# Gated delta rule, windowed attention and feed-forward block over 512 tokens

A Trainium2 kernel in raw Bass, and a series of changes to it. Each change is traced through the code, then its result is given.

The kernel normalises 16 meta and 512 sequence tokens and projects them with streamed weight blocks split into high and low parts. It then runs a chunked gated delta rule next to windowed attention, mixes the two and applies a feed-forward network. In the delta rule, each chunk and head group `g` inverts a unit triangular matrix level by level: `g` builds `XT` from level 0, `i` transposes it into `X`, and for each further level `y` and `z` form the correction that DVE subtracts and, below the last level, `x` refreshes the transpose, until `p` multiplies by the inverse. `plan` puts the stages of `delta_order` into one list, in which the PE fills PSUM banks and ACT and DVE empty them. Each bank has a `filled` and a `taken` semaphore, and `bank_uses` numbers the uses of each bank, so that `wait_free`, `wait_filled` and `wait_taken` compare a semaphore with a use's number.

## The inputs

The reference program's inputs, by name, type and shape:

~~~text
x: float32 [1, 512, 1024]
meta: float32 [16, 1024]
ln_in_g: float32 [1024]
ln_in_b: float32 [1024]
w_in: float32 [1, 1024, 7696]
b_in: float32 [1, 7696]
attn_sinks: float32 [1, 16]
conv_w: float32 [1, 4, 3072]
a_log: float32 [1, 8]
dt_bias: float32 [1, 8]
gdn_norm_g: float32 [1, 128]
w_branch_a: float32 [1, 1024, 1024]
w_branch_b: float32 [1, 1024, 1024]
w_out: float32 [1, 1024, 1024]
b_out: float32 [1, 1024]
ln1_g: float32 [1, 1024]
ln1_b: float32 [1, 1024]
w_ffn_in: float32 [1, 1024, 5632]
w_ffn_out: float32 [1, 2816, 1024]
ln2_g: float32 [1, 1024]
ln2_b: float32 [1, 1024]
~~~

## The kernel

This version passes the check below. Parts that the changes do not touch are left out, as marked.

~~~python
from contextlib import ExitStack
import numpy as np
import concourse.bass as bass
from concourse import mybir
F32 = mybir.dt.float32
F32R = mybir.dt.float32r
ALU = mybir.AluOpType
ACT = mybir.ActivationFunctionType
AX_X = mybir.AxisListType.X
P = 128
D = 1024
KT = D // P
SEQ = 512
META = 16
NT = META + SEQ
HALF = NT // 2
TT = SEQ // P
ATT_CHUNK = 64
NAC = SEQ // ATT_CHUNK
WIN = 2 * ATT_CHUNK
A_HEADS, A_KV, DH = 16, 4, 64
GH, DK = 8, 128
CONV_K = 4
FFN = -(-8 * D // (3 * 256)) * 256
FT = FFN // P
ALPHA = 2.0 ** 0.25
NORMS = TT + 1
LATE = 3
RING = 3
B_GDN = 0
B_BA = 3 * GH
B_Z = B_BA + 1
B_SIDE = B_Z + GH
SIDE_AKV = 4
SIDE_AQ = SIDE_AKV + KT
SIDE = SIDE_AQ + 2 * KT
B_BB = B_SIDE + SIDE
B_BA2 = B_BB + KT
B_OUT = B_BA2 + KT
B_F1 = B_OUT + KT
B_F2 = B_F1 + 2 * FT
NBLOCKS = B_F2 + FT
C_IDENT, C_INCL, C_GT, C_ONES, C_LEVEL = 0, 1, 2, 3, 4
LEVELS = 7
NCONST = C_LEVEL + LEVELS
COL_BIAS = 0
NBIAS = B_BB
COL_CONV = NBIAS
COL_NORM = COL_CONV + 3 * GH * CONV_K
COL_SINK = COL_NORM + 1
NCOLS = COL_SINK + 8
R_LNIN, R_BOUT, R_LN1, R_LN2, NROWS = 0, 2, 3, 5, 7
S_BIAS, S_ALOG, S_DT, NSHORT = 0, 16, 24, 32
LN_EPS, NORM_EPS = 1e-5, 1e-6
def chunk_of(n):
    return (0, META) if n == 0 else (META + P * (n - 1), P)
INPUT_TILES = [0, 1, TT, *range(2, TT)]
def token_span(i):
    t = INPUT_TILES[i]
    return (0, META) if t == TT else (META + P * t, P)
def on_vector(i):
    return i == 1 or i >= 4 and i % 2 == 0
def levels_of(n):
    return META.bit_length() - 1 if n == 0 else LEVELS
def bank_uses():
    use, count = {}, [0] * 8
    def add(bank, *key):
        use[key] = (bank, count[bank])
        count[bank] += 1
# ... lines 70 to 72 left out
    add(5, "decays")
    for stage, n, g in delta_order():
        add(4 + g + 2 * WHICH_BANK[stage[0]], stage, n, g)
    for j in range(4):
        add(4 + j, "values", j)
    for a in range(NUNITS):
        add(4 + a % 2, "scores", a)
        add(6 + a % 2, "turn", a)
        if a % 2:
            add(1 + 2 * (a // 2 % 2), "pv", a // 2)
    for t in range(TT):
        add(4 + t, "out", 0, t)
    for t in range(TT):
        add(t, "out", 1, t)
    for t in range(TT):
        add(4 + 2 * (t % 2), "h1T", t)
    for half in range(2):
        for t in range(TT):
            add(t + 4 * (1 - half), "ffn", half, t)
    return use
def filled_before(use, key):
    bank, count = use[key]
    return count - sum(1 for k, (b, c) in use.items()
                       if b == bank and c < count and k[0] in ("out", "ffn") and k[2] == TT - 1)
WHICH_BANK = {"k": 0, "q": 1, "v": 0, "d": 1, "g": 0, "w": 1, "i": 0, "y": 1, "z": 0, "x": 1,
              "s": 0, "p": 1, "r": 0, "o": 1, "t": 0, "f": 1}
OUTPUTS_AFTER = "y2"
def delta_order():
    order = []
    for n in range(TT + 1):
        stages = ["k"] + ["q"] * (n > 0) + ["v", "d", "g"] + ["w"] * (n > 0) + ["i"]
        last = levels_of(n) - 1
        for level in range(1, last + 1):
            stages += [f"y{level}", f"z{level}"] + [f"x{level}"] * (level < last)
        stages += ["s"] * (n > 0) + ["p"] + ["r", "o"] * (n > 0) + ["t"] * (n < TT)
        for stage in stages:
            order += [(stage, n, g) for g in range(2)]
            if stage == OUTPUTS_AFTER and n > 1:
                order += [("f", n - 1, g) for g in range(2)]
    return order + [("f", TT, g) for g in range(2)]
BEHIND = {("t", 1): 18, ("d", 1): 10, ("w", 1): 5, ("i", 0): 8, ("i", 1): 8}
TAIL_BLOCKS = 2
HEAD_BLOCKS = 4
ATT_LAG = 3
def plan():
    todo = [("block", b) for b in range(B_SIDE)]
    todo.insert(B_Z + 2, ("logits",))
    todo.insert(B_Z + 6, ("decays",))
    side = [(b, k) for b in range(B_SIDE, B_BB) for k in range(KT)]
    def step(side, count):
        for _ in range(min(count, len(side))):
            b, k = side.pop(0)
            todo.append(("side", b, k))
            if k == KT - 1:
                todo.append(("sideend", b))
    order = delta_order()
    spread = len(side) - TAIL_BLOCKS * KT
    shares = np.cumsum([0] + [BEHIND.get((stage, g), 2) for stage, n, g in order])
    for m, (stage, n, g) in enumerate(order):
        if (stage, n, g) == ("f", TT, 0):
            step(side, len(side) - KT)
        todo.append(("delta", stage, n, g))
        step(side, int(spread * shares[m + 1] // shares[-1] - spread * shares[m] // shares[-1]))
    step(side, len(side))
    todo.append(("reload",))
# ... lines 138 to 145 left out
NUNITS = NAC * 4
def unit(a):
    return a // 4, a // 2 % 2, a % 2
def build(nc, x, meta, wstream, consts, cols, rows, short, out):
    with ExitStack() as ctx:
        place = {}
        def sb(name, shape, offset, dt=F32):
            place[name] = offset
            return nc.alloc_sbuf_tensor_at(name, shape, dt, offset=offset)
        class Region:
            def __init__(self, at, end):
                self.at, self.end = at, end
            def __call__(self, name, shape, dt=F32):
                t = sb(name, shape, self.at, dt)
                self.at += -(-4 * int(np.prod(shape[1:])) // 32) * 32
                assert self.at <= self.end, (name, self.at, self.end)
                return t
        def sem(name):
            return ctx.enter_context(nc.semaphore(name))
        KB = 1024
        BASE = 2 * KB
# ... lines 167 to 201 left out
        RINGS = BASE + 10 * KB
# ... lines 203 to 206 left out
        H = RINGS + 36 * KB
        h = sb("h", [P, TT, D], H)
        HT = H + 16 * KB
# ... lines 210 to 235 left out
        U = at_work("U", [P, 2, 4, P])
        UL = [at_work(f"UL{i}", [P, 2, 4, P]) for i in range(2)]
        AT = at_work("AT", [P, 2, 4, P])
        XT = at_work("XT", [P, 2, 4, P])
        X = at_work("X", [P, 2, 4, P])
        Y = at_work("Y", [P, 2, 4, P])
# ... lines 242 to 272 left out
        ps = ctx.enter_context(nc.psum_tensor("ps", [P, 8, 512], F32))
        k_windows = nc.dram_tensor("k_windows", (P, 2, NAC, META + WIN), F32).ap()
        v_rows = nc.dram_tensor("v_rows", (P, 2, NT), F32).ap()
        q_rows = nc.dram_tensor("q_rows", (P, NAC, KT, ATT_CHUNK), F32).ap()
        gates = nc.dram_tensor("gates", (2 * KT, P, SEQ), F32).ap()
# ... lines 278 to 332 left out
        steps = plan()
        use = bank_uses()
        def levels_before(n):
            return sum(levels_of(m) for m in range(n))
        def tile_index(b):
            return b if b < B_OUT else b - KT
        def slot_of(b):
            return tile_index(b) % 2, tile_index(b) // 2
        def wait_free(eng, *key):
            bank, before = use[key]
            if before:
                eng.wait_ge(taken[bank], before)
        def wait_filled(eng, *key):
            eng.wait_ge(filled[use[key][0]], filled_before(use, key) + 1)
        def wait_taken(eng, *key):
            bank, before = use[key]
            eng.wait_ge(taken[bank], before + 1)
        def heads(t, g, c, w):
            return t[:c, g, :, :w]
        def bank4(key, c, w):
            return ps[:c, use[key][0], :].rearrange("p (h t) -> p h t", h=4)[:, :, :w]
        def over_heads(i, c):
            return cst[:c, i, :c].unsqueeze(1).to_broadcast([c, 4, c])
        def per_head(t, c, w):
            return t.unsqueeze(2).to_broadcast([c, 4, w])
        def norm_tile(i):
            if i <= TT:
                t = INPUT_TILES[i]
                if t == TT:
                    return xin[:META, i, :], hmeta[:, :], META, lnrow
                return xin[:, i, :], h[:, t, :], P, lnrow
            if i <= 2 * TT:
                t = i - TT - 1
                return h[:, t, :], h[:, t, :], P, orow[:, 1:3, :]
            t = i - 2 * TT - 1
            return res[:, t, :], res[:, t, :], P, frow
        def normed_before(i):
            return sum(on_vector(m) == on_vector(i) for m in range(i))
        def wait_normed(eng, i):
            eng.wait_ge(normed_by_vector if on_vector(i) else normed_by_pool, normed_before(i) + 1)
        def stored_before(j):
            return sum(16 * (4 if i < 2 else 1) for i in range(j % 3, min(j, SIDE), 3))
        def window_of(c):
            return META + ATT_CHUNK * max(c - 1, 0), ATT_CHUNK if c == 0 else WIN
        def pair_view(bank):
            return ps[:, bank:bank + 2, :].rearrange("p b (k t) -> p (b k) t", t=P)
        block = ctx.enter_context(nc.Block())
        @block.sync
        def _(sp):
            def load_x(i):
                t = INPUT_TILES[i]
                src = x[P * t:P * (t + 1), :] if t < TT else meta
                sp.dma_start(xin[:src.shape[0], i, :], src).then_inc(x_landed[i], 16)
            for i in range(3):
# ... lines 387 to 410 left out
        def _(pe):
            ident = cst[:, C_IDENT, :]
            def tile_step(b, k, inh, inl, first):
# ... lines 414 to 426 left out
                if k == KT - 1:
                    mm.then_inc(w_used, 1)
            def tile_part(b, part, ks, inh, inl, n, bank, col0):
                slot, before = slot_of(b)
# ... lines 431 to 439 left out
                if part == 1 and ks[-1] == KT - 1:
                    mm.then_inc(w_used, 1)
            def projection_step(b, k):
                narrow = b > B_BA and not B_SIDE <= b < B_SIDE + SIDE_AKV
                tile_step(b, k, hTh, hTl, META if narrow else 0)
# ... lines 445 to 455 left out
            def turn_tile(i, key, src, c):
                wait_normed(pe, i)
                wait_free(pe, *key)
                bank = use[key][0]
                for k in range(KT):
                    mm = nc.tensor.transpose(ps[:, bank + k // 4, (k % 4) * P:(k % 4) * P + c],
                                             src[:, k * P:(k + 1) * P], ident[:c, :c])
                mm.then_inc(filled[bank], 1)
            def turn_logits():
                slot, before = slot_of(B_BA)
                pe.wait_ge(freed[slot], before + 1)
                for n in range(TT + 1):
                    t0 = chunk_of(n)[0]
                    mm = nc.tensor.transpose(ps[:, 4, n * 16:n * 16 + 16], ba_cols[:, t0:t0 + P], ident[:16, :16])
                mm.then_inc(filled[4], 1)
            def decays():
                pe.wait_ge(const_landed, 3 * 16)
                pe.wait_ge(prep, 4)
                for n in range(TT + 1):
                    c = chunk_of(n)[1]
                    for m, mat in enumerate((C_INCL, C_GT, C_ONES)):
                        at = (3 * n + m) * GH
                        mm = nc.tensor.matmul(ps[:, 5, at:at + GH], cst[:c, mat, :], la[:c, n, :],
                                              start=(n == 0 and m == 0), stop=(n == TT and m == 2),
                                              skip_group_check=True)
                mm.then_inc(filled[5], 1)
            def delta(stage, n, g):
                t0, c = chunk_of(n)
                key = (stage, n, g)
                bank = use[key][0]
                last = levels_of(n) - 1
                if key == ("k", 0, 0):
                    pe.wait_ge(silu_done, 3 * GH)
                wait_free(pe, *key)
                toks = slice(t0, t0 + c)
                kind, level = stage[0], int(stage[1:] or 0)
                if kind == "d":
                    pe.wait_ge(tri_ready, 2 * n + g + 1)
                    nc.tensor.matmul(bank4(key, c, c), cst[:c, C_GT, :c], heads(tri_la, g, c, c),
                                     start=True, stop=True).then_inc(filled[bank], 1)
                    return
                if kind == "i":
                    pe.wait_ge(xt_ready[g], n + 1)
                elif kind == "y":
                    pe.wait_ge(level_ready[g], levels_before(n) + level + 1)
                    wait_taken(pe, "i" if level == 1 else f"x{level - 1}", n, g)
                elif kind == "z":
                    wait_taken(pe, f"y{level}", n, g)
                elif kind == "x":
                    wait_taken(pe, f"z{level}", n, g)
                elif kind == "s" or kind == "r":
                    wait_taken(pe, "t", n - 1, g)
                elif kind == "p":
                    wait_taken(pe, f"z{last}", n, g)
                    if n:
                        pe.wait_ge(r_ready[g], n)
                    else:
                        wait_taken(pe, "v", n, g)
                elif kind == "o":
                    wait_taken(pe, "p", n, g)
                    wait_taken(pe, "w", n, g)
                elif kind == "t":
                    pe.wait_ge(vdec_ready[g], n + 1)
                    wait_taken(pe, "k", n, g)
                elif kind == "f":
                    pe.wait_ge(o_ready[g], n)
                for j in range(4):
                    head = 4 * g + j
                    wide = ps[:c, bank, j * P:(j + 1) * P]
                    square = ps[:c, bank, j * P:j * P + c]
                    full = ps[:, bank, j * P:(j + 1) * P]
                    if kind in "kqv":
                        mm = nc.tensor.transpose(wide, {"k": kr, "q": qr, "v": vr}[kind][:, head, toks], ident)
                    elif kind in "ix":
                        mm = nc.tensor.transpose(square, XT[:c, g, j, :c], ident[:c, :c])
                    elif kind == "f":
                        mm = nc.tensor.transpose(full, oraw[:, g, j, :], ident)
                    else:
                        dst, lhs, rhs = {
                            "g": (square, kr[:, head, toks], kr[:, head, toks]),
                            "w": (square, kr[:, head, toks], qr[:, head, toks]),
                            "y": (square, UL[level % 2][:c, g, j, :c], X[:c, g, j, :c]),
                            "z": (square, Y[:c, g, j, :c], XT[:c, g, j, :c]),
                            "s": (wide, kr[:, head, toks], state[:, head, :]),
                            "p": (wide, XT[:c, g, j, :c], vtok[:c, g, j, :]),
                            "r": (wide, qr[:, head, toks], state[:, head, :]),
                            "o": (wide, AT[:c, g, j, :c], vnew[:c, g, j, :]),
                            "t": (full, ktok[:c, g, j, :], vdec[:c, g, j, :]),
                        }[kind]
                        mm = nc.tensor.matmul(dst, lhs, rhs, start=True, stop=True)
                mm.then_inc(filled[bank], 1)
            def values():
                pe.wait_ge(av_loaded, 16)
                for j in range(4):
                    wait_free(pe, "values", j)
                    for m in range(4):
                        pr, w = divmod(4 * j + m, NAC)
                        rows_ = META if w == NAC - 1 else WIN
                        t0 = 0 if w == NAC - 1 else META + ATT_CHUNK * w
                        mm = nc.tensor.transpose(ps[:rows_, 4 + j, m * P:(m + 1) * P],
                                                 avT[:, pr, t0:t0 + rows_], ident)
                    mm.then_inc(filled[4 + j], 1)
            def scores(a):
                c, pr, e = unit(a)
# ... lines 560 to 564 left out
                for ip in range(2):
                    q = aqT[part, c, 4 * pr + 2 * ip:4 * pr + 2 * ip + 2, :].rearrange("p i t -> p (i t)")
                    at = ip * (META + WIN)
                    bank = 4 + a % 2
                    mm = nc.tensor.matmul(ps[:, bank, at:at + META + w], q, kwin[part, pr, c, 0:META + w],
                                          start=(ip == 0), stop=(ip == 1), skip_group_check=True)
                mm.then_inc(filled[bank], 1)
            def turn_probs(a):
                w = window_of(unit(a)[0])[1]
                wait_free(pe, "turn", a)
                pe.wait_ge(prob_ready, a + 1)
                bank, s = 6 + a % 2, a % 4
                for ip in range(2):
                    nc.tensor.transpose(ps[:w, bank, ip * P:(ip + 1) * P], prob[:, s, ip, META:META + w], ident)
                    mm = nc.tensor.transpose(ps[:META, bank, (2 + ip) * P:(3 + ip) * P], prob[:, s, ip, 0:META], ident)
                mm.then_inc(filled[bank], 1)
            def weighted_values(a):
                c, pr, e = unit(a)
# ... lines 583 to 594 left out
                if e:
                    mm.then_inc(filled[bank], 1)
            def output_blocks(first, name, half, blocks, acth, actl, act_ready):
                early = blocks - (LATE if half else 0)
                order = [(kb, t) for kb in range(early) for t in range(TT)]
                order += [(kb, t) for t in range(TT) for kb in range(early, blocks)]
                for kb, t in order:
# ... lines 602 to 617 left out
                    if t == TT - 1:
                        mm.then_inc(w_used, 1)
                    elif kb == blocks - 1:
                        mm.then_inc(filled[bank], 1)
            pe.wait_ge(ident_landed, 16)
            def turn_input(i):
                _, src, c, _ = norm_tile(i)
                turn_tile(i, ("hT", i), src, c)
            def first_part(b, part, ks):
                tile_part(b, part, ks, hTh, hTl, HALF, 2 * b + part, 0)
# ... lines 628 to 669 left out
            def turn_h1(t):
                turn_tile(TT + 1 + t, ("h1T", t), h[:, t, :], P)
            def ffn_part(b, part, ks):
                tile_part(b, part, ks, h1h, h1l, 2 * P, 2 * slot_of(b)[0], 2 * P * part)
# ... lines 674 to 693 left out
        def _(act):
            own = [0]
            def step(ins):
                own[0] += 1
                ins.then_inc(act_step, 1)
                act.wait_ge(act_step, own[0])
            def split_hi(b):
                if b >= NBLOCKS:
                    return
                act.wait_ge(w_landed[b % RING], 16 * (b // RING + 1))
                if b >= RING:
                    act.wait_ge(w_used, b - RING + 1)
                nc.scalar.activation(whi[:, b % RING, :], wst[:, b % RING, :], ACT.Copy).then_inc(w_hi, 1)
            def scale_tile(i):
                _, dst, c, _ = norm_tile(i)
                act.wait_ge(gained, i + 1)
                act.wait_ge(rstd_ready, i + 1)
                m = i % NORMS
                nc.scalar.activation(dst, dst, ACT.Identity, scale=rstd[:c, m:m + 1]).then_inc(scaled, 1)
            def hi_of_tile(key, dst, at, c):
                wait_filled(act, *key)
                src = pair_view(use[key][0])[:, :, :c]
                nc.scalar.activation(dst[:, :, at:at + c], src, ACT.Copy).then_inc(hT_hi, 1)
            def projection(b):
                slot, before = slot_of(b)
# ... lines 719 to 727 left out
                elif b == B_BA:
                    dst = ba_cols[:, :].rearrange("p (j t) -> p j t", j=2)
                    nc.scalar.activation(dst, wide[:16], ACT.Copy).then_inc(freed[slot], 1)
                else:
                    nc.scalar.activation(sz[:, b - B_Z, :], narrow, ACT.Silu, bias=bias).then_inc(freed[slot], 1)
            def silu_of_conv(b):
                act.wait_ge(conv_done, b + 1)
                dst = (kr, vr, qr)[b // GH][:, b % GH, :]
                nc.scalar.activation(dst, cacc[:, b % 2, :], ACT.Silu).then_inc(silu_done, 1)
            def log_decay_terms():
                act.wait_ge(prep, 2)
                step(nc.scalar.activation(soft[:], soft[:], ACT.Exp, scale=-1.0))
                step(nc.scalar.activation(soft[:], soft[:], ACT.Ln, bias=1.0))
                step(nc.scalar.activation(neg_a[:], srt[:, S_ALOG:S_ALOG + GH], ACT.Exp))
                nc.scalar.activation(beta[:], logits[:, :, 0:GH], ACT.Tanh, scale=0.5).then_inc(prep_act, 1)
            def decays():
                wait_filled(act, "decays")
                src = ps[:, 5, 0:3 * GH * (TT + 1)].rearrange("p (n m h) -> p n m h", m=3, h=GH)
                nc.scalar.activation(eg[:], src, ACT.Exp).then_inc(taken[5], 1)
            def delta(stage, n, g):
                c = chunk_of(n)[1]
                key = (stage, n, g)
                bank = use[key][0]
                kind = stage[0]
                if kind == "k":
                    wait_filled(act, *key)
                    nc.scalar.activation(heads(ktok, g, c, P), bank4(key, c, P), ACT.Copy)
                    if n > 1:
                        act.wait_ge(oss_ready[g], n - 1)
                    nc.scalar.activation(heads(ksq, g, c, P), bank4(key, c, P), ACT.Square).then_inc(taken[bank], 1)
                elif kind == "q":
                    wait_filled(act, *key)
                    nc.scalar.activation(heads(qsq, g, c, P), bank4(key, c, P), ACT.Square).then_inc(taken[bank], 1)
                elif kind == "d":
                    wait_filled(act, *key)
                    if n > 2:
                        act.wait_ge(yl_ready[g], n - 2)
                    nc.scalar.activation(heads(dec, g, c, c), bank4(key, c, c), ACT.Exp).then_inc(taken[bank], 1)
                elif kind in "ixy":
                    wait_filled(act, *key)
                    dst = Y if kind == "y" else X
                    nc.scalar.activation(heads(dst, g, c, c), bank4(key, c, c), ACT.Copy).then_inc(taken[bank], 1)
                elif kind == "f":
                    wait_taken(act, *key)
                    t0 = chunk_of(n)[0]
                    nc.scalar.activation(yh[:, 4 * g:4 * g + 4, t0:t0 + P], youT[:, g], ACT.Copy).then_inc(yh_ready[g], 1)
            def store_side(j):
                if j < SIDE_AQ:
                    slot, before = slot_of(B_SIDE + j)
                    act.wait_ge(freed[slot], before + 1)
                else:
                    act.wait_ge(side_ready, j - SIDE_AQ + 1)
                src, stored = side[:, j % 3, :], side_stored[j % 3]
                frames = src[:, META:]
                if j < 2:
                    behind = frames[:, 0:SEQ - ATT_CHUNK].rearrange("p (c t) -> p c t", t=ATT_CHUNK)
                    own_ = frames[:, ATT_CHUNK:].rearrange("p (c t) -> p c t", t=ATT_CHUNK)
                    to = k_windows[:, j]
                    act.dma_start(to[:, :, 0:META],
                                  src[:, 0:META].unsqueeze(1).to_broadcast([P, NAC, META])).then_inc(stored, 16)
                    act.dma_start(to[:, 0, META:], frames[:, 0:WIN]).then_inc(stored, 16)
                    act.dma_start(to[:, 1:, META:META + ATT_CHUNK], behind).then_inc(stored, 16)
                    act.dma_start(to[:, 1:, META + ATT_CHUNK:], own_).then_inc(stored, 16)
                elif j < SIDE_AKV:
                    act.dma_start(v_rows[:, j - 2, :], src).then_inc(stored, 16)
                elif j < SIDE_AQ:
                    chunks = src[:, 0:SEQ].rearrange("p (c t) -> p c t", t=ATT_CHUNK)
                    act.dma_start(q_rows[:, :, j - SIDE_AKV, :], chunks).then_inc(stored, 16)
                else:
                    act.dma_start(gates[j - SIDE_AQ], src[:, 0:SEQ]).then_inc(stored, 16)
            def side_tile(b):
# ... lines 799 to 816 left out
            def load_gate(m):
                act.dma_start(gate[:, m % 2, :], gates[m]).then_inc(gate_loaded[m % 2], 16)
# ... lines 819 to 831 left out
            def values():
                for j in range(4):
# ... lines 834 to 838 left out
                    if w0:
                        ins = nc.scalar.activation(vmeta[:, pr, :], ps[:META, 4 + j, 3 * P:4 * P], ACT.Copy)
                    ins.then_inc(taken[4 + j], 1)
            def attention(a):
                b = a - ATT_LAG
                if 0 <= b < NUNITS:
# ... lines 845 to 848 left out
                    nc.scalar.activation(pT[:w, b % 2], src[:w, 0:2], ACT.Copy)
                    nc.scalar.activation(pTm[:, b % 2], src[:META, 2:4], ACT.Copy).then_inc(taken[bank], 1)
                if a < NUNITS:
                    w = META + window_of(unit(a)[0])[1]
# ... lines 853 to 861 left out
                    act.wait_ge(sink_ready, a + 1)
                    nc.scalar.activation(sink_exp[:, s, :], sink_arg[:, s, :], ACT.Exp).then_inc(taken[4 + s], 1)
                b = a - ATT_LAG - 1
                if 0 <= b < NUNITS and b % 2:
# ... lines 866 to 869 left out
                    nc.scalar.activation(yah[:, 4 * pr:4 * pr + 4, ATT_CHUNK * c:ATT_CHUNK * (c + 1)], src,
                                         ACT.Copy).then_inc(ya_hi, 1)
            def next_gate(m):
                if m + 2 < 2 * KT:
                    slot, before = slot_of(B_BB + m)
                    act.wait_ge(freed[slot], before + 1)
                    load_gate(m + 2)
            def merged_hi(m):
                act.wait_ge(merged_ready, m + 1)
                nc.scalar.activation(mgh[:, m, :], merged[:, m, :], ACT.Copy).then_inc(mg_hi, 1)
            scale_tile(0)
            scale_tile(2)
# ... lines 882 to 933 left out
            for f in range(FT):
# ... lines 935 to 941 left out
                act.wait_ge(freed[up], upbefore + 1)
                nc.scalar.activation(hidh[:, f, :], hid[:, f % 2, :], ACT.Copy).then_inc(hid_hi, 1)
                if f == 0:
                    act.dma_start(frow[:], rows[R_LN2:R_LN2 + 2, :].partition_broadcast(P)).then_inc(rows_landed, 16)
# ... lines 946 to 950 left out
        def _(dve):
            own = [0]
            def step(ins):
                own[0] += 1
                ins.then_inc(dve_step, 1)
                dve.wait_ge(dve_step, own[0])
            def tell(ins, semaphore, value):
                ins.then_inc(semaphore, 1)
                dve.wait_ge(semaphore, value)
            def take(ins, *key):
                bank, before = use[key]
                tell(ins, taken[bank], before + 1)
            def free_slot(ins, b):
                slot, before = slot_of(b)
                tell(ins, freed[slot], before + 1)
            def half_stats(i, j):
                src, _, c, _ = norm_tile(i)
                step(nc.vector.bn_stats(st6[:c, i % NORMS, j, :], src[:, 512 * j:512 * (j + 1)]))
            def variance(i):
                _, _, c, _ = norm_tile(i)
                m = i % NORMS
                step(nc.vector.bn_aggr(mv[:c, m, :], st6[:c, m, :, :]))
                tell(nc.vector.tensor_scalar(var_eps[:c, m:m + 1], mv[:c, m, 1:2], LN_EPS, None, ALU.add),
                     var_ready, i + 1)
            def gain_tile(i):
                src, dst, c, rows_ = norm_tile(i)
                mean = mv[:c, i % NORMS, 0:1]
                tell(nc.vector.scalar_tensor_tensor(out=dst, in0=src, scalar=mean, in1=rows_[:c, 0, :],
                                                    op0=ALU.subtract, op1=ALU.mult), gained, i + 1)
            def finish_tile(i):
                _, dst, c, rows_ = norm_tile(i)
                dve.wait_ge(rstd_ready, i + 1)
                m = i % NORMS
                tell(nc.vector.scalar_tensor_tensor(out=dst, in0=dst, scalar=rstd[:c, m:m + 1], in1=rows_[:c, 1, :],
                                                    op0=ALU.mult, op1=ALU.add), normed_by_vector, normed_before(i) + 1)
            def lo_of_tile(key, hi, lo, at, c, n):
                dve.wait_ge(hT_hi, n + 1)
                src = pair_view(use[key][0])[:, :, :c]
                s = slice(at, at + c)
                ins = nc.vector.tensor_tensor(lo[:, :, s], src, hi[:, :, s].bitcast(F32), ALU.subtract)
                bank, before = use[key]
                ins.then_inc(taken[bank], 1)
                dve.wait_ge(taken[bank], before + 1)
            def convolve(b):
                slot, before = slot_of(b)
# ... lines 996 to 1027 left out
            def delta(stage, n, g):
# ... lines 1029 to 1033 left out
                if kind == "k":
# ... lines 1035 to 1042 left out
                    step(nc.vector.reciprocal(rk2[:c, g, :], kss[:c, g, :]))
                    step(tt(rho[:c, g, :], rk2[:c, g, :], beta[:c, n, hs], ALU.mult))
                elif kind == "q":
                    wait_taken(dve, *key)
                    step(nc.vector.tensor_reduce(qss[:c, g, :], heads(qsq, g, c, P), AX_X, ALU.add))
                    tell(nc.vector.tensor_scalar(qss[:c, g, :], qss[:c, g, :], NORM_EPS, None, ALU.add),
                         qss_ready[g], n)
                elif kind == "v":
                    wait_filled(dve, *key)
                    dve.wait_ge(knorm_ready[g], n + 1)
                    take(tt(heads(vtok, g, c, P), bank4(key, c, P), per_head(knorm[:c, g, :], c, P), ALU.mult), *key)
                elif kind == "g":
                    wait_filled(dve, *key)
                    take(tt(heads(U, g, c, c), bank4(key, c, c), heads(dec, g, c, c), ALU.mult), *key)
                    step(tt(heads(U, g, c, c), heads(U, g, c, c), per_head(rho[:c, g, :], c, c), ALU.mult))
                    mask_level(n, g, c, 0)
                    tell(tt(heads(XT, g, c, c), over_heads(C_IDENT, c), heads(UL[0], g, c, c), ALU.subtract),
                         xt_ready[g], n + 1)
                elif kind == "w":
                    wait_filled(dve, *key)
                    take(tt(heads(AT, g, c, c), bank4(key, c, c), heads(dec, g, c, c), ALU.mult), *key)
                elif kind == "d":
                    wait_taken(dve, *key)
                    step(tt(heads(dec, g, c, c), heads(dec, g, c, c), over_heads(C_INCL, c), ALU.mult))
                elif kind == "i":
                    mask_level(n, g, c, 1)
                elif kind == "y":
                    if int(stage[1:]) + 1 < levels_of(n):
                        mask_level(n, g, c, int(stage[1:]) + 1)
                elif kind == "z":
                    wait_filled(dve, *key)
                    take(tt(heads(XT, g, c, c), heads(XT, g, c, c), bank4(key, c, c), ALU.subtract), *key)
                elif kind == "s":
                    wait_filled(dve, *key)
                    take(tt(heads(Y, g, c, P), bank4(key, c, P), per_head(neg_eg[:c, n, hs], c, P), ALU.mult), *key)
                    tell(tt(heads(vtok, g, c, P), heads(vtok, g, c, P), heads(Y, g, c, P), ALU.add), r_ready[g], n)
                elif kind == "p":
                    wait_filled(dve, *key)
                    take(tt(heads(vnew, g, c, P), bank4(key, c, P), per_head(rho[:c, g, :], c, P), ALU.mult), *key)
                elif kind == "r":
                    wait_filled(dve, *key)
                    take(tt(heads(oraw, g, c, P), bank4(key, c, P), per_head(eg[:c, n, 0, hs], c, P), ALU.mult), *key)
                elif kind == "o":
                    wait_filled(dve, *key)
                    take(tt(heads(oraw, g, c, P), heads(oraw, g, c, P), bank4(key, c, P), ALU.add), *key)
                    dve.wait_ge(rq_ready[g], n)
                    step(nc.vector.tensor_scalar(rq[:, g, :], rq[:, g, :], DK ** -0.5, None, ALU.mult))
                    step(tt(rq2[:, g, :], rq[:, g, :], rq[:, g, :], ALU.mult))
                    step(tt(osq[:, g], oraw[:, g], oraw[:, g], ALU.mult))
                    step(nc.vector.tensor_reduce(oss[:, g, :], osq[:, g], AX_X, ALU.add))
                    step(nc.vector.scalar_tensor_tensor(out=oss[:, g, :], in0=oss[:, g, :], scalar=1.0 / DK,
                                                        in1=rq2[:, g, :], op0=ALU.mult, op1=ALU.mult))
                    tell(nc.vector.tensor_scalar(oss[:, g, :], oss[:, g, :], NORM_EPS, None, ALU.add), oss_ready[g], n)
                    if n == TT:
                        scale_output(n, g)
                elif kind == "t":
                    s = state[:, hs, :]
                    if n:
                        step(tt(s, s, per_head(eg[:, n, 2, hs], P, P), ALU.mult))
                    wait_filled(dve, *key)
                    if n:
                        take(tt(s, s, bank4(key, P, P), ALU.add), *key)
                    else:
                        take(nc.vector.tensor_copy(s, bank4(key, P, P)), *key)
                elif kind == "f":
                    wait_filled(dve, *key)
                    gated = sz[:, hs, t0 - META:t0 - META + P]
                    take(nc.vector.scalar_tensor_tensor(out=youT[:, g], in0=bank4(key, P, P),
                                                        scalar=col[:, COL_NORM:COL_NORM + 1], in1=gated,
                                                        op0=ALU.mult, op1=ALU.mult), *key)
            def mask_level(n, g, c, level):
                tell(nc.vector.tensor_tensor(heads(UL[level % 2], g, c, c), heads(U, g, c, c),
                                             over_heads(C_LEVEL + level, c), ALU.mult),
                     level_ready[g], levels_before(n) + level + 1)
            def scale_output(n, g):
                dve.wait_ge(onorm_ready[g], n)
                step(nc.vector.tensor_tensor(onorm[:, g, :], onorm[:, g, :], rq[:, g, :], ALU.mult))
                tell(nc.vector.tensor_tensor(oraw[:, g], oraw[:, g], per_head(onorm[:, g, :], P, P), ALU.mult),
                     o_ready[g], n)
            def gate_of_side(b):
                j = b - B_SIDE
                if j < SIDE_AQ:
                    return
                slot, before = slot_of(b)
                dve.wait_ge(freed[slot], before + 1)
                s = side[:, j % 3, 0:SEQ]
                tell(nc.vector.tensor_scalar(s, s, 0.5, 0.5, ALU.mult, ALU.add), side_ready, j - SIDE_AQ + 1)
# ... lines 1130 to 1175 left out
            def wait_half(name, half, t, last_block):
                if t < TT - 1:
                    wait_filled(dve, name, half, t)
                else:
                    dve.wait_ge(w_used, last_block + 1)
            def add_mixer(half, t):
                wait_half("out", half, t, B_OUT + KT // 2 * (half + 1) - 1)
                dst = h[:, t, 512 * half:512 * (half + 1)]
                take(nc.vector.tensor_tensor(dst, dst, ps[:, use[("out", half, t)][0], :], ALU.add), "out", half, t)
                half_stats(TT + 1 + t, half)
            def add_ffn(half, t):
                wait_half("ffn", half, t, B_F2 + FT // 2 * (half + 1) - 1)
                cs = slice(512 * half, 512 * (half + 1))
                take(nc.vector.scalar_tensor_tensor(out=res[:, t, cs], in0=h[:, t, cs], scalar=ALPHA,
                                                    in1=ps[:, use[("ffn", half, t)][0], :],
                                                    op0=ALU.mult, op1=ALU.add), "ffn", half, t)
                half_stats(2 * TT + 1 + t, half)
# ... lines 1193 to 1195 left out
            def input_stats(i):
                dve.wait_ge(x_landed[i], 16)
                half_stats(i, 0)
                half_stats(i, 1)
                variance(i)
            def input_lo(i):
                lo_of_tile(("hT", i), hTh, hTl, *token_span(i), i)
# ... lines 1203 to 1271 left out
        def _(pool):
            def split_lo(b):
                if b >= NBLOCKS:
                    return
                s = b % RING
                pool.wait_ge(w_hi, b + 1)
                if b >= RING:
                    pool.wait_ge(w_used, b - RING + 1)
                nc.gpsimd.tensor_tensor(wlo[:, s, :], wst[:, s, :], whi[:, s, :].bitcast(F32),
                                        ALU.subtract).then_inc(w_lo, 1)
            def power(dst, src, exponent, semaphore, wait, value):
                pool.wait_ge(wait, value)
                nc.gpsimd.tensor_tensor(dst, src, exponent, ALU.pow).then_inc(semaphore, 1)
            def norm_power(i):
                c = norm_tile(i)[2]
                m = slice(i % NORMS, i % NORMS + 1)
                power(rstd[:c, m], var_eps[:c, m], minus_half[:c, 0:1], rstd_ready, var_ready, i + 1)
            def add_offset(i):
                _, dst, c, rows_ = norm_tile(i)
                pool.wait_ge(scaled, normed_before(i) + 1)
                nc.gpsimd.tensor_tensor(dst, dst, rows_[:c, 1, :], ALU.add).then_inc(normed_by_pool, 1)
            def delta(stage, n, g):
                c = chunk_of(n)[1]
                kind = stage[0]
# ... lines 1296 to 1302 left out
                elif kind == "p" and n < TT:
                    wait_taken(pool, stage, n, g)
                    tt(heads(vdec, g, c, P), heads(vnew, g, c, P), per_head(eg[:c, n, 1, hs], c, P),
                       ALU.mult).then_inc(vdec_ready[g], 1)
                elif kind == "o":
                    power(onorm[small], oss[small], minus_half[:c, 0:4], onorm_ready[g], oss_ready[g], n)
                elif kind == "f":
                    t0 = chunk_of(n)[0]
                    pool.wait_ge(yh_ready[g], n)
                    at = (slice(None), hs, slice(t0, t0 + P))
                    tt(yl[at], youT[:, g], yh[at].bitcast(F32), ALU.subtract).then_inc(yl_ready[g], 1)
            def normalise_probs(a):
                if 0 <= a < NUNITS:
                    w = META + window_of(unit(a)[0])[1]
                    pr_ = prob[:, a % 4, :, 0:w]
                    pool.wait_ge(arec_ready, a + 1)
                    nc.gpsimd.tensor_tensor(pr_, pr_, arec[:, a % 4, :].unsqueeze(2).to_broadcast([P, 2, w]),
                                            ALU.mult).then_inc(prob_ready, 1)
            def norms(first):
                norm_power(first)
                add_offset(first)
                for i in (1, 2, 3):
                    norm_power(first + i)
                add_offset(first + 2)
# ... lines 1327 to 1338 left out
            for what, *at in steps:
                if what in ("block", "sideend"):
                    b = at[0]
                    split_lo(b + RING)
                    if b >= B_BA2:
                        m = b - B_BA2
                        pool.wait_ge(mg_hi, m + 1)
                        nc.gpsimd.tensor_tensor(mgl[:, m, :], merged[:, m, :], mgh[:, m, :].bitcast(F32),
                                                ALU.subtract).then_inc(mg_lo, 1)
                elif what == "delta":
                    delta(*at)
# ... lines 1350 to 1357 left out
            for f in range(FT):
# ... lines 1359 to 1362 left out
                nc.gpsimd.tensor_tensor(hidl[:, f, :], hid[:, f % 2, :], hidh[:, f, :].bitcast(F32),
                                        ALU.subtract).then_inc(hid_lo, 1)
            for b in range(B_F2, NBLOCKS - RING):
                split_lo(b + RING)
            norms(2 * TT + 1)
def constant_matrices():
    j, i = np.mgrid[0:P, 0:P]
    mats = [j == i, j <= i, j > i, j >= 0]
    for level in range(LEVELS):
        size = 1 << level
        mats.append((i // (2 * size) == j // (2 * size)) & (i // size % 2 == 1) & (j // size % 2 == 0))
    return np.ascontiguousarray(np.stack(mats, 1).astype(np.float32))
# ... lines 1375 to 1386 left out
    def columns(w, which):
        return w[:, which].reshape(KT, P, P).transpose(1, 0, 2).reshape(P, D)
    def rows_of(w, half):
        part = w[:, 512 * half:512 * (half + 1)].reshape(-1, 2, P, 512)
        return list(part.transpose(0, 2, 1, 3).reshape(-1, P, D))
# ... lines 1392 to 1416 left out
def kernel(**inputs):
# ... lines 1418 to 1421 left out
    args = [nc.dram_tensor(f"in_{k}", v.shape, F32, kind="ExternalInput").ap() for k, v in arrays.items()]
    result = nc.dram_tensor("out_0", (SEQ, D), F32, kind="ExternalOutput").ap()
# ... lines 1424 to 1427 left out
~~~

## The check

Each version is built for the chip and then run in the instruction-level simulator with its race detector on. The run must end, and the outputs must be finite and agree with the reference within bounds. A version can fail by a data race (a PSUM bank conflict among them), a semaphore race, a deadlock, NaN or inf, wrong values, a read of memory that it has not written, or a refusal by the build. The simulator fills memory that was never written with NaN and refuses most reads of bytes that still belong to an earlier tile.

## Change 1, to the kernel above

~~~diff
--- before.py
+++ after.py
@@ -498,7 +498,7 @@
                     pe.wait_ge(xt_ready[g], n + 1)
                 elif kind == "y":
                     pe.wait_ge(level_ready[g], levels_before(n) + level + 1)
-                    wait_taken(pe, "i" if level == 1 else f"x{level - 1}", n, g)
+                    wait_taken(pe, "i" if level == 1 else f"z{level - 1}", n, g)
                 elif kind == "z":
                     wait_taken(pe, f"y{level}", n, g)
                 elif kind == "x":
~~~

The change makes the PE's `y{level}` matmuls, above level 1, wait for the take of `z{level-1}` rather than of `x{level-1}`. Two things are to be checked: whether the count that `wait_free` demands on `y`'s own bank includes ACT's `x{level-1}` copy into `X` before the PE reads `X`, and whether `taken` on the `z` bank counts DVE's `z{level-1}` subtraction at the value waited for.

`WHICH_BANK` gives `y` and `x` the value 1, so both use bank `6 + g`, and the stage list runs `y1`, `z1`, `x1`, `y2`. If `x1` is use m of that bank, `y2` is use m+1, and `wait_free(pe, *key)` holds the PE until `taken[6 + g]` reaches m+1. Every delta fill waits for all earlier takes of its bank, so takes follow uses one for one, and increment m+1 is the one on ACT's copy of `x1` into `X`. An `f` after `y2` is counted in the same bank and leaves `x2` ahead of `y3`. The read of `X` therefore follows ACT's copy.

`z` has the value 0 and uses bank `4 + g`, where nothing stands between `z1` and `y2`. With `z1` as use p, the new wait asks for p+1, which `take` attaches to DVE's subtraction into `XT`. The PE's `x1`, earlier in its order, already waited for that same value. The new wait never holds the PE, so it can close no circle, and no operand has changed.

Verdict: it passes the check.

Result: the version passed the check.

## Change 2, on top of change 1

~~~diff
--- before.py
+++ after.py
@@ -94,7 +94,7 @@
     bank, count = use[key]
     return count - sum(1 for k, (b, c) in use.items()
                        if b == bank and c < count and k[0] in ("out", "ffn") and k[2] == TT - 1)
-WHICH_BANK = {"k": 0, "q": 1, "v": 0, "d": 1, "g": 0, "w": 1, "i": 0, "y": 1, "z": 0, "x": 1,
+WHICH_BANK = {"k": 0, "q": 1, "v": 0, "d": 1, "g": 0, "w": 1, "i": 0, "y": 1, "z": 0, "x": 0,
               "s": 0, "p": 1, "r": 0, "o": 1, "t": 0, "f": 1}
 OUTPUTS_AFTER = "y2"
 def delta_order():
@@ -103,7 +103,7 @@
         stages = ["k"] + ["q"] * (n > 0) + ["v", "d", "g"] + ["w"] * (n > 0) + ["i"]
         last = levels_of(n) - 1
         for level in range(1, last + 1):
-            stages += [f"y{level}", f"z{level}"] + [f"x{level}"] * (level < last)
+            stages += [f"y{level}"] + [f"x{level - 1}"] * (level > 1) + [f"z{level}"]
         stages += ["s"] * (n > 0) + ["p"] + ["r", "o"] * (n > 0) + ["t"] * (n < TT)
         for stage in stages:
             order += [(stage, n, g) for g in range(2)]
@@ -351,6 +351,8 @@
             return t[:c, g, :, :w]
         def bank4(key, c, w):
             return ps[:c, use[key][0], :].rearrange("p (h t) -> p h t", h=4)[:, :, :w]
+        def even(t, level):
+            return t.rearrange("p (b two s) -> p b two s", two=2, s=1 << level)[:, :, 0]
         def over_heads(i, c):
             return cst[:c, i, :c].unsqueeze(1).to_broadcast([c, 4, c])
         def per_head(t, c, w):
@@ -523,19 +525,23 @@
                     head = 4 * g + j
                     wide = ps[:c, bank, j * P:(j + 1) * P]
                     square = ps[:c, bank, j * P:j * P + c]
+                    h2 = c // 2
+                    left = square[:, 0:h2]
                     full = ps[:, bank, j * P:(j + 1) * P]
                     if kind in "kqv":
                         mm = nc.tensor.transpose(wide, {"k": kr, "q": qr, "v": vr}[kind][:, head, toks], ident)
                     elif kind in "ix":
-                        mm = nc.tensor.transpose(square, XT[:c, g, j, :c], ident[:c, :c])
+                        src = (XT if kind == "i" else X)[:c, g, j, :c]
+                        mm = nc.tensor.transpose(square, src, ident[:c, :c])
                     elif kind == "f":
                         mm = nc.tensor.transpose(full, oraw[:, g, j, :], ident)
                     else:
                         dst, lhs, rhs = {
                             "g": (square, kr[:, head, toks], kr[:, head, toks]),
                             "w": (square, kr[:, head, toks], qr[:, head, toks]),
-                            "y": (square, UL[level % 2][:c, g, j, :c], X[:c, g, j, :c]),
-                            "z": (square, Y[:c, g, j, :c], XT[:c, g, j, :c]),
+                            "y": (left, UL[level % 2][:c, g, j, :c], even(X[:c, g, j, :c], level)),
+                            "z": (left, XT[:c, g, j, :c], Y[:c, g, j, :h2]) if level < last else
+                                 (left[:h2], Y[:c, g, j, :h2], XT[:c, g, j, h2:c]),
                             "s": (wide, kr[:, head, toks], state[:, head, :]),
                             "p": (wide, XT[:c, g, j, :c], vtok[:c, g, j, :]),
                             "r": (wide, qr[:, head, toks], state[:, head, :]),
@@ -765,8 +771,9 @@
                     nc.scalar.activation(heads(dec, g, c, c), bank4(key, c, c), ACT.Exp).then_inc(taken[bank], 1)
                 elif kind in "ixy":
                     wait_filled(act, *key)
-                    dst = Y if kind == "y" else X
-                    nc.scalar.activation(heads(dst, g, c, c), bank4(key, c, c), ACT.Copy).then_inc(taken[bank], 1)
+                    dst = {"i": X, "x": XT, "y": Y}[kind]
+                    w = c // 2 if kind == "y" else c
+                    nc.scalar.activation(heads(dst, g, c, w), bank4(key, c, w), ACT.Copy).then_inc(taken[bank], 1)
                 elif kind == "f":
                     wait_taken(act, *key)
                     t0 = chunk_of(n)[0]
@@ -1071,7 +1078,14 @@
                         mask_level(n, g, c, int(stage[1:]) + 1)
                 elif kind == "z":
                     wait_filled(dve, *key)
-                    take(tt(heads(XT, g, c, c), heads(XT, g, c, c), bank4(key, c, c), ALU.subtract), *key)
+                    level, h2 = int(stage[1:]), c // 2
+                    if level < levels_of(n) - 1:
+                        size = 1 << level
+                        old = heads(X, g, c, c).rearrange("p h (b two s) -> p h b two s", two=2, s=size)[:, :, :, 0]
+                        new = bank4(key, c, h2).rearrange("p h (b s) -> p h b s", s=size)
+                    else:
+                        old, new = XT[:h2, g, :, h2:c], bank4(key, h2, h2)
+                    take(tt(old, old, new, ALU.subtract), *key)
                 elif kind == "s":
                     wait_filled(dve, *key)
                     take(tt(heads(Y, g, c, P), bank4(key, c, P), per_head(neg_eg[:c, n, hs], c, P), ALU.mult), *key)
~~~

The change updates even column blocks of `X` in place at `z`, transposes `X` into `XT` at `x`, halves `Y`, moves `x` to `z`'s bank and runs `x{level-1}` after `y{level}`. Two things are to be checked: whether each `z{level}` reads `XT` only after ACT's `x{level-1}` copy, and whether the compact `Y` and last-level block leave the full inverse in `XT` for `p`.

The stages now run `y1`, `z1`, `y2`, `x1`, `z2`, and `x` and `z` share bank `4 + g`. With `x1` as use m, `z2` is use m+1, and its `wait_free` asks for m+1 takes, the last being ACT's copy into `XT`. Conversely, that copy waits for `x1`'s fill, and matmuls complete in program order (the Trainium skill, "TensorE: Matmul & The Clock Gate"), so `z1` has finished reading `XT`. DVE's update of `X` at `z2` likewise waits for a fill behind the reads of `y2` and `x1`. Each `z` has its `XT`.

Before a level of size s, `X` is block diagonal with blocks of s, and the mask pairs even rows of `U` with odd columns. `UL` transposed times `X` is thus zero outside even column blocks, so a `Y` of `c // 2` columns drops nothing. At the last level s is 8 of 16 or 64 of 128. Only `XT[:h2, g, :, h2:c]` changes there; `x{last-1}` wrote the rest. `p` reads the full inverse.

Verdict: it passes the check.

Result: the version passed the check.

## Change 3, on top of change 2

~~~diff
--- before.py
+++ after.py
@@ -103,7 +103,7 @@
         stages = ["k"] + ["q"] * (n > 0) + ["v", "d", "g"] + ["w"] * (n > 0) + ["i"]
         last = levels_of(n) - 1
         for level in range(1, last + 1):
-            stages += [f"y{level}"] + [f"x{level - 1}"] * (level > 1) + [f"z{level}"]
+            stages += [f"y{level}", f"z{level}"] + [f"x{level}"] * (level < last)
         stages += ["s"] * (n > 0) + ["p"] + ["r", "o"] * (n > 0) + ["t"] * (n < TT)
         for stage in stages:
             order += [(stage, n, g) for g in range(2)]
@@ -503,6 +503,8 @@
                     wait_taken(pe, "i" if level == 1 else f"z{level - 1}", n, g)
                 elif kind == "z":
                     wait_taken(pe, f"y{level}", n, g)
+                    if level > 1:
+                        wait_taken(pe, f"x{level - 1}", n, g)
                 elif kind == "x":
                     wait_taken(pe, f"z{level}", n, g)
                 elif kind == "s" or kind == "r":
~~~

The change puts `x{level}` back directly after `z{level}` and adds a PE wait in `z{level}` for the take of `x{level-1}`. Two things are to be checked: whether `y{level}`, which waits for `z{level-1}` but not for `x{level-1}`, finds `X` complete, and whether every engine's order lets the take of `x{level-1}` arrive before `z{level}` needs it.

From `i` on, `X` has two writers within a chunk: ACT's copy at `i`, and DVE's subtraction at each `z` below the last level. The table `{"i": X, "x": XT, "y": Y}` sends the copy of `x` to `XT`, so `x{level-1}` only reads `X`. The PE's wait for `z{level-1}` in `y{level}` covers the last write to `X`. The next one, at `z{level}`, waits for that stage's fill, which the PE completes behind the transposes of `x{level-1}` and the matmuls of `y{level}`. `X` is complete and stays so while it is read.

The list is `z1`, `x1`, `y2`, `z2`, with `x` and `z` in bank `4 + g`. With `x1` as use m, `z2` is use m+1. `wait_free` in `z2` asks for m+1 takes, and the added `wait_taken` asks for the same m+1. `x1` needs only `z1`'s take, and ACT's copy needs only `x1`'s fill, both issued ahead of `z2`. No step waits for a later one, and `z2` reads the refreshed `XT`.

Verdict: it passes the check.

Result: the version passed the check.

## Change 4, to the kernel above

~~~diff
--- before.py
+++ after.py
@@ -103,7 +103,7 @@
         stages = ["k"] + ["q"] * (n > 0) + ["v", "d", "g"] + ["w"] * (n > 0) + ["i"]
         last = levels_of(n) - 1
         for level in range(1, last + 1):
-            stages += [f"y{level}", f"z{level}"] + [f"x{level}"] * (level < last)
+            stages += [f"y{level}"] + [f"x{level - 1}"] * (level > 1) + [f"z{level}"]
         stages += ["s"] * (n > 0) + ["p"] + ["r", "o"] * (n > 0) + ["t"] * (n < TT)
         for stage in stages:
             order += [(stage, n, g) for g in range(2)]
~~~

The change moves each `x{level-1}` transpose from directly after `z{level-1}` to between `y{level}` and `z{level}`, leaving all waits as printed. Two things are to be checked: whether the `wait_taken` on `x{level-1}` in `y{level}` can be met at that point of the PE's order, and whether `X` holds the transpose of the updated `XT` when `y{level}` reads it.

`y` and `x` both have the value 1 in `WHICH_BANK`, so for `g` = 0 they use bank 6. Let r uses of it precede the delta stages. In chunk 0 the stages `d`, `y1`, `y2` and `x1` are then uses r, r+1, r+2 and r+3. `wait_free` for `y2` asks for r+2 takes, the last two of which ACT supplies by taking `d` and `y1`. The unchanged `wait_taken` names `x1`, so it asks for `taken[6]` of r+4.

The circle closes at once. The PE stands before `y2`, and `x1` follows it in the PE's own order. ACT stands in `wait_filled` for `y2`, which needs `filled[6]` at r+3 while only r+2 fills exist. `taken[6]` stays at r+2. The PE releases no further weight blocks, so the weight splits and loads stop as well.

As to `X`, `x1` stands behind `y2`, so only the copy made at `i` exists at that point. `y2` would read a transpose without level 1. That is a second fault, never reached because the wait comes first and blocks for good.

Verdict: it deadlocks.

Result: the version deadlocked.

~~~text
DeadlockException: Deadlock detected!
simulate(): machine quiescent with 27 timeline(s) still parked — deadlock:
  core 0 I-10795: parked on SemWait { wait: SyncWait { sync_type: semaphore, id: 111, ant_name: Some("w_hi"), wait_mode: sem_ge_imm, wait_value: Some(38), wait_reg: None }, receive_overhead_ns: 8 }
  core 0 I-11382: parked on SemWait { wait: SyncWait { sync_type: semaphore, id: 112, ant_name: Some("w_lo"), wait_mode: sem_ge_reg, wait_value: None, wait_reg: Some("SP_tmp_173") }, receive_overhead_ns: 0 }
  core 0 I-1903: parked on DeviceAcquire { device: Engine { engine: PE, component: WAIT_STAGE }, role: OTHER, parts: DeviceParts { mask: 65535, mode: 0 } }
[cut]
~~~

## Change 5, on top of change 2

~~~diff
--- before.py
+++ after.py
@@ -94,7 +94,7 @@
     bank, count = use[key]
     return count - sum(1 for k, (b, c) in use.items()
                        if b == bank and c < count and k[0] in ("out", "ffn") and k[2] == TT - 1)
-WHICH_BANK = {"k": 0, "q": 1, "v": 0, "d": 1, "g": 0, "w": 1, "i": 0, "y": 1, "z": 0, "x": 0,
+WHICH_BANK = {"k": 0, "q": 1, "v": 0, "d": 1, "g": 0, "w": 1, "i": 0, "y": 1, "z": 0, "x": 1,
               "s": 0, "p": 1, "r": 0, "o": 1, "t": 0, "f": 1}
 OUTPUTS_AFTER = "y2"
 def delta_order():
~~~

The change moves the `x` stages from the PSUM bank that `z` uses to the one that `y` uses. Two things are to be checked: whether `wait_free` and the wait on `y{level}` together order `z{level}`'s reads of `XT` after ACT's `x{level-1}` copy, and whether the bank counts built by `bank_uses` keep `x{level-1}` from overwriting `y{level}` before it is taken.

With `x` at 1, bank `4 + g` holds `z1` and then `z2` with no `x1` between them, so `wait_free` in `z2` asks only for takes up to that of `z1`. Bank `6 + g` holds `y2` as use m and `x1` as use m+1 in chunk 0. `wait_taken(pe, f"y{level}", n, g)` asks for m+1 takes, while ACT's copy of `x1` is the take that makes m+2. No wait in `z2` reaches that copy.

In chunk 0, `g` = 0, the PE issues `x1` and goes on to `z2`, which reads `XT[:c, g, j, :c]`. ACT's copy into `XT` waits only for `x1`'s fill, which precedes `z2` on the PE. Neither the write nor the read waits for the other, so they race on `XT`, and `z2` can use the transpose from before level 1.

The counts of the second place do hold: `wait_free` for `x1` asks for m+1 takes, so `y2` is emptied before the transposes land. The unordered pair on `XT` decides.

Verdict: it fails with a data race.

Result: the version failed with a data race.

~~~text
RaceCondition: Single-core race (core 0)
WRITE(XT_110) without proper synchronization with prior op READ(XT_110) which is PE instruction #1615, but this WRITE is only synchronized with PE instructions through #1604.
Prior Instruction I-1940 :  PE Matmult wait:S[taken6]>=5 out=[dt.float32@ps_set+2048:[[4096, 16], [1, 8]]] in=[dt.float32@Y_112_set:[[1024, 16], [1, 8]], dt.float32@XT_110_set:[[1024, 16], [1, 16]]] start_tensor_calc=True stop_tensor_calc=True tile_size=(32, 32) tile_position=(0, 0) 
Current Instruction I-7335 : ACT Activation wait:S[filled6]>=6 out=[dt.float32@XT_110_set:[[1024, 16], [128, 4], [1, 16]]] in=[dt.float32@ps_set+3072:[[4096, 16], [128, 4], [1, 16]], 0, 1, 0] func=ActivationFunctionType.Copy  update:S[taken6]++1
~~~

## Change 6, to the kernel above

~~~diff
--- before.py
+++ after.py
@@ -351,6 +351,8 @@
             return t[:c, g, :, :w]
         def bank4(key, c, w):
             return ps[:c, use[key][0], :].rearrange("p (h t) -> p h t", h=4)[:, :, :w]
+        def even(t, level):
+            return t.rearrange("p (b two s) -> p b two s", two=2, s=1 << level)[:, :, 0]
         def over_heads(i, c):
             return cst[:c, i, :c].unsqueeze(1).to_broadcast([c, 4, c])
         def per_head(t, c, w):
@@ -527,7 +529,8 @@
                     if kind in "kqv":
                         mm = nc.tensor.transpose(wide, {"k": kr, "q": qr, "v": vr}[kind][:, head, toks], ident)
                     elif kind in "ix":
-                        mm = nc.tensor.transpose(square, XT[:c, g, j, :c], ident[:c, :c])
+                        src = (XT if kind == "i" else X)[:c, g, j, :c]
+                        mm = nc.tensor.transpose(square, src, ident[:c, :c])
                     elif kind == "f":
                         mm = nc.tensor.transpose(full, oraw[:, g, j, :], ident)
                     else:
~~~

The change adds an `even` helper and makes the `x` stages transpose `X` rather than `XT`, while `i` still transposes `XT`. Two things are to be checked: whether `X`, as `x{level}` reads it, contains the subtraction that DVE makes at `z{level}`, and whether ACT's copy of that transpose leaves in `X` the operand that `y{level+1}` needs.

DVE's branch for `z` writes `heads(XT, g, c, c)` and nothing else, while from `i` on in a chunk `X` is written only by ACT, at `i` and at `x`. Let A be the level 0 part of `U`. `g` sets `XT` to I − A, and `i` leaves its transpose, I − Aᵀ, in `X`. `z1` then subtracts the level 1 correction from `XT`. When `x1` reads `X`, it finds I − Aᵀ without that correction.

ACT's copy for `x1` goes back into `X`, which becomes I − A: upper triangular and still only level 0. `y2` needs the transpose of the updated `XT`, lower triangular with blocks of 4. It multiplies the level 2 part of `U`, transposed, by the wrong matrix, and `z2` subtracts from `XT` a correction formed from that product. Each later `x` only flips `X` between the two forms, and `p` multiplies by the spoilt `XT`.

The waits are unaffected: ACT overwrites `X` behind `x1`'s fill, and `y2` waits for the take of `x1`. `even` is called nowhere. The outputs are finite but wrong.

Verdict: it gives wrong values.

Result: the version gave wrong values.

~~~text
output 0 (1, 512, 1024): relative error 3.970e-01 (under 2e-2 is asked for); farthest at (0, 328, 578): -24.699495315551758 for 54.35976791381836
~~~

## Change 7, on top of change 2

~~~diff
--- before.py
+++ after.py
@@ -503,6 +503,8 @@
                     wait_taken(pe, "i" if level == 1 else f"z{level - 1}", n, g)
                 elif kind == "z":
                     wait_taken(pe, f"y{level}", n, g)
+                    if level > 1:
+                        wait_taken(pe, f"x{level - 1}", n, g)
                 elif kind == "x":
                     wait_taken(pe, f"z{level}", n, g)
                 elif kind == "s" or kind == "r":
@@ -531,8 +533,7 @@
                     if kind in "kqv":
                         mm = nc.tensor.transpose(wide, {"k": kr, "q": qr, "v": vr}[kind][:, head, toks], ident)
                     elif kind in "ix":
-                        src = (XT if kind == "i" else X)[:c, g, j, :c]
-                        mm = nc.tensor.transpose(square, src, ident[:c, :c])
+                        mm = nc.tensor.transpose(square, XT[:c, g, j, :c], ident[:c, :c])
                     elif kind == "f":
                         mm = nc.tensor.transpose(full, oraw[:, g, j, :], ident)
                     else:
~~~

The change adds a PE wait in `z{level}` for the take of `x{level-1}` and makes the `x` stages transpose `XT` rather than `X`. Two things are to be checked: whether the added wait can be met where `x{level-1}` stands in the PE's order, and whether the `XT` that ACT writes at `x{level-1}` carries the update that DVE made at `z{level-1}`.

The order is `y2`, `x1`, `z2`, with `x` and `z` in bank `4 + g`. With `x1` as use m, `z2` is use m+1, and `wait_free` already asks for m+1 takes. The added `wait_taken` asks for the same number, and `x1` precedes `z2` on the PE. The wait is met, and the read of `XT` follows ACT's copy.

Below the last level, DVE's branch for `z` sets `old` from `heads(X, g, c, c)`, so the corrections go into `X`. With A as the level 0 part of `U`, `XT` is I − A after `g`, and no `z` below the last changes it. `x1` now transposes that `XT`, and ACT copies the result into `XT`, which becomes I − Aᵀ without level 1.

`z2` then multiplies with the wrong triangle as `lhs`. Chunk 0 makes 2 such flips and a 128-token chunk 5, and the corrections of levels 1 to last − 1 are never subtracted from `XT`. The last `z` subtracts one block, formed from the wrong operands, and `p` multiplies by this matrix. The values are wrong.

Verdict: it gives wrong values.

Result: the version gave wrong values.

~~~text
output 0 (1, 512, 1024): relative error 6.073e-01 (under 2e-2 is asked for); farthest at (0, 465, 854): 35.15986633300781 for -61.96453094482422
~~~
